# A change to a kernel

A Trainium2 kernel in raw Bass. Each change is traced through the code before it is run; then its result is given, and at the end why.

## The inputs

From the reference program:

~~~python
D_MODEL = 1024
BATCH = 1
SEQ = 512
DEPTH = 1
MIX_A = D_MODEL // 2
MIX_B = D_MODEL - MIX_A
CHUNK = 128
A_GROUPS = 4
A_GROUP_DIM = MIX_A // A_GROUPS
B_HEAD_DIM = 64
B_HEADS = MIX_B // B_HEAD_DIM
LORA_W = 64
LORA_A = 64
LORA_G = 160
RWKV_COLS = 3 * MIX_B + LORA_W + LORA_A + LORA_G
IN_COLS = 2 * MIX_A + RWKV_COLS
FFN_HIDDEN = ((8 * D_MODEL + 3 * 256 - 1) // (3 * 256)) * 256
ALPHA = (2 * DEPTH) ** 0.25
BETA = (8 * DEPTH) ** -0.25
LN_EPS = 1e-5
GN_EPS = 64e-5
D_MIX = D_MODEL
D_NSA = D_MIX // 2
D_CONV = D_MIX - D_NSA
HEAD_DIM = 64
N_HEADS = D_NSA // HEAD_DIM
N_KV = 2
REP = N_HEADS // N_KV
KV_W = N_KV * HEAD_DIM
N_GATES = 3 * N_HEADS
D_IN = D_NSA + 6 * KV_W + N_GATES + 3 * D_CONV
L_CMP = 32
S_CMP = 16
L_SLC = 64
N_SEL = 16
WINDOW = 512
Q_BLOCK = 128
CMP_HIDDEN = 256
CONV_W = 3
D_FF = 2816
N_BUCKETS = 32
MAX_DIST = 128
RMS_EPS = 1e-6
NEG = -1e30
FORCE_BONUS = 1e4
_drawn_inputs = setup_inputs
def setup_inputs(seed=0):
    out = dict(first_inputs(seed))
    for name, value in second_inputs(seed + 1).items():
        if name != "x":
            out[name + "_2"] = value
    return out
def setup_inputs(seed=0):
    import zlib
    import numpy as np
    out = dict(_drawn_inputs(seed))
    spreads = {}
    factors = {'b_ada': 2.867,
     'sg_ln_g': 8.0,
     'sg_ln_b': 38.459,
     'b_s': 4.264,
     'w_up': 7.739,
     'a0': 8.0,
     'k_k': 36.487,
     'k_a': 8.0,
     'lnx_g': 8.0,
     'lnx_b': 40.588,
     'pe_cmp_k_2': 3.769}
    for name, (base, spread) in spreads.items():
        noise = np.random.default_rng([zlib.crc32(name.encode()), seed]).standard_normal(out[name].shape)
        drawn = base * np.exp(spread * noise) if base else spread * noise
        out[name] = jnp.asarray(drawn.astype(out[name].dtype))
    for name, factor in factors.items():
        out[name] = (out[name] * factor).astype(out[name].dtype)
    return out
~~~

## The kernel

This version passes the check below. Parts that the changes do not touch are left out, as marked.

~~~python
import math
import numpy as np
import concourse.bass as bass
from concourse import mybir
F32 = mybir.dt.float32
F32R = mybir.dt.float32r
ACT = mybir.ActivationFunctionType
ALU = mybir.AluOpType
AX_X = mybir.AxisListType.X
P = 128
SEQ = 512
TT = SEQ // P
DM = 1024
KC = DM // P
# ... lines 15 to 17 left out
CH = 32
NCH = P // CH
FFN = 2816
FT = FFN // P
# ... lines 22 to 48 left out
        at, n = CONSTS[name]
# ... lines 50 to 55 left out
    half = (j // 16) == (i // 16)
# ... lines 57 to 73 left out
    win = [("lora0", ((lora, 256),)), ("lora1", ((lora + 160, 128),))]
# ... lines 75 to 91 left out
    for part, name in ((1, "cg"), (2, "xt"), (0, "bg")):
# ... lines 93 to 98 left out
UNITS = weight_units()
UNIT_AT = {u[0]: n for n, u in enumerate(UNITS)}
UNIT_SIZE = [u[3] * sum(w for _, w in u[4]) for u in UNITS]
UNIT_START = [sum(UNIT_SIZE[:n]) for n in range(len(UNITS) + 1)]
SPLIT_UNITS = [n for n, u in enumerate(UNITS) if u[1] != "w_ada"]
# ... lines 104 to 110 stand in the diff
    def done(self, ins, sem=None):
        sem = self.own if sem is None else sem
        self.count[sem.name] = self.count.get(sem.name, 0) + 1
        ins.then_inc(sem, 1)
        self.last = (sem, self.count[sem.name])
    def settle(self):
        self.eng.wait_ge(*self.last)
    def step(self, ins, sem=None):
        self.done(ins, sem)
        self.settle()
class Banks:
    def __init__(self):
        self.fills = [0] * 8
        self.drains = {"dve": [0] * 8, "act": [0] * 8}
        self.of = {}
        self.turn = 0
        self.shared = range(4, 8)
    def add(self, name, bank=None, dve=0, act=0, unit=None):
# ... lines 129 to 131 left out
        before = {e: self.drains[e][bank] for e in self.drains}
# ... lines 133 to 136 left out
        after = {e: self.drains[e][bank] for e in self.drains}
        self.of[name] = (bank, self.fills[bank] if unit is None else SPLIT_AT[UNIT_AT[unit]] + 1, before, after,
                         unit is not None)
def plan_banks():
    b = Banks()
    turn = [0]
    def dense(name, drains):
        pair = 2 * (turn[0] % 2)
        turn[0] += 1
        for j, drain in enumerate(drains):
            b.add((name, j), pair + j, unit=name if j == len(drains) - 1 else None, **drain)
    def dense_rows(name, last_unit, act=0):
# ... lines 149 to 156 left out
        dense(name, drains=[dict(dve=1, act=1)] * (1 if name == "lora1" else 2))
        if name == "lora0":
            b.add("bias", act=1)
        for step in EARLY.get(name, ()):
            plan_prep(b, *step)
    for name in ("pv0", "pv1", "pu0", "pu1"):
        dense(name, drains=[dict(act=1)] * 2)
        for step in EARLY.get(name, ()):
            plan_prep(b, *step)
    b.shared = range(8)
    for kind, *args in CHUNK_SCHEDULE:
# ... lines 168 to 184 left out
            for h in range(2):
                b.add(("y", args[0], h), dve=1)
# ... lines 187 to 199 stand in the diff
                            ("bonus", 13, dict(dve=1)), ("g", 13, dict(act=1))):
        if at == part:
# ... lines 202 to 248 left out
        for n, (stage, q) in enumerate(STAGE_ORDER):
# ... lines 250 to 260 left out
    for n, step in enumerate(chain):
# ... lines 262 to 267 left out
    for part in range(7):
        order += [("norm", 2, part), ("norm", 3, part)]
        if part in (1, 2, 3, 4, 5):
# ... lines 271 to 280 left out
FIRST_UNITS = ("cmp", "q0", "q1", "slc", "win", "gates")
# ... lines 282 to 284 left out
    return [(st, slot - lag) for st, lag in (("scores", 0), ("turn2", 2), ("values", 3))
            if 0 <= slot - lag < len(ITEMS)]
# ... lines 287 to 295 stand in the diff
            kv = "k" if name == "q1" else "v"
            if name == "win":
                b.add(("turn_v", "slc"), act=1)
# ... lines 299 to 302 left out
    for n, name in enumerate(SLOT_UNITS):
        dense(name, drains=[dict(act=1) if name[:2] == "cg" else dict(dve=1)] * 2)
# ... lines 305 to 307 left out
                b.add((st, item), **(dict(act=1) if by_act else dict(dve=1)))
# ... lines 309 to 316 stand in the diff
def build(nc, src, out):
# ... lines 318 to 321 left out
    def place(name, shape, dt=F32, at=None):
        size = (4 * int(np.prod(shape[1:])) + 31) // 32 * 32
        if at is None:
            at = byte["at"]
            byte["at"] += size
        t = nc.alloc_sbuf_tensor_at(name, list(shape), dt, offset=at)
        return t, at + size
# ... lines 329 to 333 left out
    act_at = byte["at"]
    slots_at = act_at - 2 * SPLIT * 8192
    act_hi, _ = place("act_hi", [P, KC, SEQ], F32R)
    act_lo, _ = place("act_lo", [P, KC, SEQ], F32R)
    xres, _ = place("xres", [P, TT, DM])
    acc, _ = place("acc", [P, 2 * DM])
    pc, _ = place("params", [P, N_COLS])
    omu, _ = place("one_minus_mu", [P, N_MU])
    oka, _ = place("one_minus_ka", [P, 4])
    affine, _ = place("affine", [P, 4, KC])
    modc, _ = place("mod_columns", [P, 2 * KC])
    ident, _ = place("ident", [P, P])
    bd64, _ = place("bd64", [P, P])
    stats, _ = place("stats", [P, 2, 6])
    mv, _ = place("mean_var", [P, TT, 2])
    rstd, _ = place("rstd", [P, TT])
    ones, _ = place("ones", [P, 1])
    bias4, _ = place("bias4", [4, SEQ])
# ... lines 352 to 387 left out
    h_temp, _ = place("h_temp", [P, 2, SEQ], F32, pair_at + 12288)
    rps = [operands[q]["ar"][:, 0, :] for q in range(2)]
    squares_y, turned_y = ([operands[q][n] for q in range(2)] for n in ("kt", "bt"))
    row_a, _ = place("row_a", [P, DM], F32, pair_at)
    row_b, _ = place("row_b", [P, DM], F32, pair_at + 4096)
# ... lines 393 to 396 left out
    relb, _ = place("relb", [P, N_HEADS], F32, z)
# ... lines 398 to 421 left out
    hid_hi, e1 = place("hid_hi", [P, FT, SEQ], F32R, arena)
    hid_lo, e1 = place("hid_lo", [P, FT, SEQ], F32R, e1)
    assert e1 <= nc.sbuf_usable_end, (e1, nc.sbuf_usable_end)
    nxt = arena
    xn2, _ = place("xn2", [P, TT, DM], F32, nxt)
# ... lines 427 to 433 left out
    gate = here("gate", [P, TT, 24])
# ... lines 435 to 456 left out
    row3, z = place("row3", [P, DM], F32, arena + 4 * TT * DM)
    rms_t, z = place("rms_t", [P, DM], F32, z)
    rms_t3, _ = place("rms_t3", [P, DM], F32, z)
    row4, z = place("row4", [P, DM], F32, act_at)
    rms_t2, z = place("rms_t2", [P, DM], F32, z)
    rms_t4, _ = place("rms_t4", [P, DM], F32, z)
    squares, z = place("squares", [P, 2 * TT], F32, byte["small"])
    x_sums, _ = place("x_sums", [P, TT], F32, z)
# ... lines 465 to 467 left out
    drained = {"dve": [sem(f"dve_drained{i}") for i in range(8)],
               "act": [sem(f"act_drained{i}") for i in range(8)]}
    raw_landed = [sem(f"raw_landed{i}") for i in range(RAW)]
    hi_ready, lo_ready, unit_used, ada_used = sem("hi_ready"), sem("lo_ready"), sem("unit_used"), sem("ada_used")
    act_step, dve_step, pool_step = sem("act_step"), sem("dve_step"), sem("pool_step")
    load = {n: sem(f"load_{n}") for n in ("x", "params", "consts", "masks", "gmlp", "rows0", "rows1", "rows2",
                                          "bias", "out", "rel", "tabs", "w1", "strip0", "strip", "rows3", "rows4")}
    S = {n: sem(n) for n in ("silu_c", "future_ready", "ada_used_pe", "ada_scaled", "xn_ready", "affine1", "h_hi", "h_lo", "shift_ready", "lora_ready",
                             "kk_raw", "kk_sq", "cs_ready", "exp_ready", "minus_ready", "r_ready", "ep_ready", "rows_free", "root_ready", "inverse_ready", "norm_root", "prep_ready",
                             "operands_ready", "u_ready", "wst_ready", "pv_ready", "pv_std", "pv_root", "gelu_ready",
                             "r0_ready", "zero_ready", "y_centred", "y_sq", "y_var", "y_norm", "yb_ready",
                             "y_hi", "y_lo", "y_lo_last", "gates_ready", "var1", "root1", "xn2_ready", "affine2", "hid_hi_ready",
                             "hid_ready", "var2", "root2", "x_ready", "x_ready_last", "x_ready2", "offset_ready", "normal_ready", "ss3", "root3", "xn3_ready", "xn3_first", "grow_ready", "strip_ready", "blk_ready", "hc_ready", "low_ready",
                             "zeroed", "cmp_scaled", "exp_done", "gate_ready", "o_ready", "upper_free", "y2_hi", "y2_lo", "squares_ready",
                             "rms_ready", "rms_root", "x_rms_ready", "x_rms_root", "x_inverse", "conv1_ready", "gelu2", "prod2", "hid2_hi", "hid2_lo", "out_ready", "keys_part", "weight_ready")}
    def job(name):
        return bank_of[name]
    def bank(name):
        return banks[job(name)[0]]
    def claim(pe, name):
        b, _, before, _, _ = job(name)
        for e in ("dve", "act"):
            if before[e]:
                pe.wait_ge(drained[e][b], before[e])
    def full_sem(name):
        b, n, _, _, by_unit = job(name)
        return (unit_used if by_unit else filled[b]), n
    def await_full(eng, name):
        eng.wait_ge(*full_sem(name))
# ... lines 497 to 502 stand in the diff
    def drain(name, by):
        return drained[by][job(name)[0]]
    def raw_ready(eng, n):
        eng.wait_ge(raw_landed[n % RAW], 16 * (n // RAW + 1))
    def col(name, j=0):
        return pc[:, COLS[name] + j:COLS[name] + j + 1]
# ... lines 509 to 514 left out
    def head_of(h):
        return slice(h * HD, (h + 1) * HD)
    def piece(t, c):
        return slice(t * P + c * CH, t * P + (c + 1) * CH)
# ... lines 519 to 534 stand in the diff
            a.done(act.activation(values[:].rearrange("p t d -> p (t d)"), bank(("turn_v", name))[:], ACT.Copy),
                   drain(("turn_v", name), "act"))
        def compress(kv):
            j = "kv".index(kv)
# ... lines 539 to 588 left out
        for n, name in enumerate(SLOT_UNITS):
            convert()
            for slot in slots_of(n):
# ... lines 592 to 599 left out
                if 0 <= slot < len(ITEMS):
# ... lines 601 to 604 left out
                    else:
                        a.step(act.activation(scores[x][:, 0:w], scores[x][:, 0:w], ACT.Exp, bias=low[:, x:x + 1],
                                              scale=-1.0, accum_out=den[:, x:x + 1]), S["exp_done"])
# ... lines 608 to 621 left out
        for k in range(PAIRS):
            await_full(act, ("turn_o", k))
            a.done(act.activation(act_hi[:, k, :], bank(("turn_o", k))[:], ACT.Copy), drain(("turn_o", k), "act"))
        act.dma_start(row3[:], src["mix_post"].partition_broadcast(P)).then_inc(load["rows3"], 16)
        def squares_of_rows(stage, e, t, temp):
            if t < TT:
                for j in range(2):
                    await_full(act, (stage, t, j))
                    a.step(act.activation(temp[:, 0:SEQ], bank((stage, t, j))[:], ACT.Square,
                                          accum_out=squares[:, 2 * t + j:2 * t + j + 1]), drain((stage, t, j), "act"))
            if t > 0 and t <= TT:
                act.wait_ge(S["rms_ready"], TT * e + t)
# ... lines 634 to 650 stand in the diff
            name = f"up2_{m}"
            pair = [acc[:, SEQ * (2 * (m % 2) + j):SEQ * (2 * (m % 2) + j) + SEQ] for j in range(2)]
# ... lines 653 to 660 left out
        for n in range(FT // 2):
            convert()
            if n == 0:
                await_full(act, (f"up2_{FT - 1}", 1))
# ... lines 665 to 674 stand in the diff
            if j:
                await_full(dve, ("hidden", "k"))
            for g in range(N_KV):
                rows = slice(HD * g, HD * g + HD)
# ... lines 679 to 781 left out
        for k in range(PAIRS):
            await_full(dve, ("turn_o", k))
            await_drained(dve, ("turn_o", k), "act")
            tt(act_lo[:, k, :], bank(("turn_o", k))[:], act_hi[:, k, :].bitcast(F32), ALU.subtract, sem=drain(("turn_o", k), "dve"))
        def mean_square(stage, t):
            for j in range(2):
                await_drained(dve, (stage, t, j), "act")
            tt(rstd[:, t:t + 1], squares[:, 2 * t:2 * t + 1], squares[:, 2 * t + 1:2 * t + 2], ALU.add)
            ts(rstd[:, t:t + 1], rstd[:, t:t + 1], 1.0 / DM, RMS_EPS, ALU.mult, ALU.add, sem=S["rms_ready"])
        def add_rms(stage, e, t, row, temp, sem):
            dve.wait_ge(S["rms_root"], TT * e + t + 1)
            d.step(V.reciprocal(rstd[:, t:t + 1], rstd[:, t:t + 1]))
            for j in range(2):
                h = slice(SEQ * j, SEQ * j + SEQ)
                stt(temp[:, h], bank((stage, t, j))[:], rstd[:, t:t + 1], row[:, h], ALU.mult, ALU.mult,
# ... lines 797 to 812 stand in the diff
            for j in range(2):
# ... lines 814 to 820 left out
            tt(pair[1], pair[1], pair[0], ALU.mult, sem=S["prod2"])
            dve.wait_ge(S["hid2_hi"], m + 1)
            tt(hid_lo[:, m, :], pair[1], hid_hi[:, m, :].bitcast(F32), ALU.subtract, sem=S["hid2_lo"])
        dve.wait_ge(load["rows4"], 16)
        for s in range(TT + 1):
            if s < TT:
# ... lines 827 to 834 stand in the diff
            pe.wait_ge(load["tabs"], 32)
            pe.wait_ge(S["blk_ready"], 8 * (j + 1))
            claim(pe, ("hidden", kv))
# ... lines 838 to 855 left out
        def gates_features():
            (hi, lo), w = next_unit("gates")
            claim(pe, ("gates", 0))
            for k in range(KC):
                mm = three(bank(("gates", 0))[0:24, :], (hi[:, k, :], lo[:, k, :]), (act_hi[:, k, :], act_lo[:, k, :]),
                           k == 0, k == KC - 1)
            mm.then_inc(full_sem(("gates", 0))[0], 1)
        def turn_v(name):
            last = 1 if name != "gates" else 0
            await_drained(pe, (name, last), "act")
            claim(pe, ("turn_v", name))
            n = 24 if name == "gates" else P
# ... lines 868 to 880 stand in the diff
                compress("k" if name == "q1" else "v")
        turn_v("win")
        turn_v("gates")
# ... lines 884 to 924 left out
        for k in range(PAIRS):
            claim(pe, ("turn_o", k))
            await_drained(pe, ("values", len(ITEMS) - 1), "dve")
            for t in range(TT):
                mm = pe.transpose(bank(("turn_o", k))[:, tok(t)], o[:, t, P * k:P * k + P], ident[:])
            fill(("turn_o", k), mm)
# ... lines 931 to 939 stand in the diff
    W_IN1 = ("lora0", "lora1", "k0", "k1", "r0", "r1", "v0", "v1", "pv0", "pv1", "pu0", "pu1")
    CHUNK_TILES = ((0, 1), (2, 3))
    def finish(sp):
        for t in range(TT):
            sp.wait_ge(S["out_ready"], t + 1)
            sp.dma_start(out[0, tok(t), :], xres[:, t, :]).then_inc(load["out"], 16)
        sp.wait_ge(load["out"], 16 * TT)
    @block.sync
    def _(sp):
        sp.dma_start(pc[:], src["params"]).then_inc(load["params"], 16)
        at, n = CONSTS["ident"]
        sp.dma_start(ident[:], const("ident")).then_inc(load["consts"], 16)
# ... lines 952 to 973 left out
        def times(out, x, y, sem=None):
# ... lines 975 to 1002 left out
    def _(pool):
        o = Order(pool, pool_step)
        def split(units):
            for n in units:
                i, size = SPLIT_AT[n], UNIT_SIZE[n]
                pool.wait_ge(hi_ready, i + 1)
                pool.tensor_tensor(wlo[i % SPLIT][:, :size], raw[n % RAW][:, :size], whi[i % SPLIT][:, :size],
                                   ALU.subtract).then_inc(lo_ready, 1)
# ... lines 1011 to 1023 left out
        for kind, *args in CHUNK_SCHEDULE:
# ... lines 1025 to 1038 left out
            elif kind == "mixer" and args[0] < 2:
                part, at, n = ((uT, 0, 4), (vT, 4, 2))[args[0]]
                pool.wait_ge(S["y_hi"], args[0] + 1)
                o.step(pool.tensor_tensor(act_lo[:, at:at + n, :], part[:, 0:n, :], act_hi[:, at:at + n, :].bitcast(F32),
                                          ALU.subtract), S["y_lo"])
                if args[0] == 0:
# ... lines 1045 to 1056 stand in the diff
        at = [0]
        def convert():
            i = at[0]
            at[0] += 1
            if i == len(SPLIT_UNITS):
                return
            n = SPLIT_UNITS[i]
            raw_ready(act, n)
            if i >= SPLIT:
                act.wait_ge(unit_used, i - SPLIT + 1)
            a.done(act.activation(whi[i % SPLIT][:, :UNIT_SIZE[n]], raw[n % RAW][:, :UNIT_SIZE[n]], ACT.Copy),
                   hi_ready)
        act.wait_ge(load["params"], 16)
        a.done(act.activation(pc[:, COLS["c"]:COLS["c"] + KC], pc[:, COLS["c"]:COLS["c"] + KC], ACT.Silu), S["silu_c"])
        act.wait_ge(S["var1"], 1)
        a.done(act.activation(rstd[:], rstd[:], ACT.Sqrt), S["root1"])
        def normalise(n, t, sem):
            act.wait_ge(S["offset_ready"], TT * n + t + 1)
            a.done(act.activation(xres[:, t, :], xres[:, t, :], ACT.Identity, bias=mv[:, t, 0:1], scale=rstd[:, t:t + 1]), sem)
        for t in range(TT):
            normalise(0, t, S["xn_ready"])
        def affine_hi(stage, part):
            if isinstance(part, str):
# ... lines 1080 to 1084 left out
            act.wait_ge(S["affine1"], part // 2 + 1)
            for k in range(KC):
                await_full(act, (stage, k))
                a.done(act.activation(act_hi[:, k, :], bank((stage, k))[:], ACT.Identity,
                                      bias=affine[:, part + 1, k:k + 1], scale=affine[:, part, k:k + 1]),
# ... lines 1090 to 1244 left out
        for kind, *args in CHUNK_SCHEDULE:
# ... lines 1246 to 1255 left out
            elif kind == "mod_rows":
                await_full(act, ("mod_rows", *args))
                a.done(act.activation(acc[:, SEQ * args[0]:SEQ * args[0] + SEQ], bank(("mod_rows", *args))[:], ACT.Copy),
# ... lines 1259 to 1277 stand in the diff
            name = f"up1_{m}"
            await_full(act, (name, 0))
            a.done(act.activation(acc[:, 0:SEQ], bank((name, 0))[:], ACT.Silu), drain((name, 0), "act"))
            await_drained(act, (name, 1), "dve")
# ... lines 1282 to 1323 stand in the diff
        V = dve
        counts = {"ada": 0}
        def ts(out, in0, s1, s2=None, op0=ALU.mult, op1=None, sem=None):
            d.step(V.tensor_scalar(out, in0, s1, s2, op0, op1) if op1 is not None else
                   V.tensor_scalar(out, in0, s1, None, op0), sem)
        def tt(out, a, b, op, sem=None):
            d.step(V.tensor_tensor(out, a, b, op), sem)
        def stt(out, a, s, b, op0, op1, sem=None):
            d.step(V.scalar_tensor_tensor(out=out, in0=a, scalar=s, in1=b, op0=op0, op1=op1), sem)
# ... lines 1333 to 1346 left out
        def offset(t):
            stt(mv[:, t, 0:1], mv[:, t, 0:1], -1.0, rstd[:, t:t + 1], ALU.mult, ALU.mult, sem=S["offset_ready"])
        def normalise():
            ts(rstd[:], mv[:, :, 1], LN_EPS, op0=ALU.add, sem=S["var1"])
            dve.wait_ge(S["root1"], 1)
            d.step(V.reciprocal(rstd[:], rstd[:]))
            for t in range(TT):
                offset(t)
        def affine_row(t, g, b, sem=None):
# ... lines 1356 to 1368 left out
                tt(act_lo[:, k, :], full, act_hi[:, k, :].bitcast(F32), ALU.subtract, sem=S["h_lo"])
        def mod_columns(sums, part, g, b, sh, sc, sem=None):
# ... lines 1371 to 1374 left out
            tt(affine[:, part + 1, :], affine[:, part + 1, :], modc[:, 0:KC], ALU.add, sem=S["affine1"])
# ... lines 1376 to 1395 left out
        def shifted(name, j, dest, mu, sem=None):
# ... lines 1397 to 1461 left out
        def add(name, o, x, y):
            d.done(V.tensor_tensor(o, x, y, ALU.add), drain(name, "dve"))
# ... lines 1464 to 1542 left out
        for kind, *args in CHUNK_SCHEDULE:
# ... lines 1544 to 1561 left out
            elif kind == "mixer" and args[0] >= 2:
                n = args[0]
                dve.wait_ge(S["y_hi"], n + 1)
                tt(act_lo[:, 4 + n, :], vT[:, n, :], act_hi[:, 4 + n, :].bitcast(F32), ALU.subtract, sem=S["y_lo_last"])
        def residual(stage, t, gate, temp):
            for j in range(2):
                h = slice(SEQ * j, SEQ * j + SEQ)
                await_full(dve, (stage, t, j))
                tt(temp[:, h], bank((stage, t, j))[:], gate[:, h], ALU.mult, sem=drain((stage, t, j), "dve"))
            stt(xres[:, t, :], xres[:, t, :], ALPHA, temp[:], ALU.mult, ALU.add)
            layer_stats(t, xres[:, t, :])
            ts(rstd[:, t:t + 1], mv[:, t, 1:2], LN_EPS, op0=ALU.add, sem=S["var1"])
        def inverse(n, t):
# ... lines 1575 to 1596 stand in the diff
            await_drained(dve, (name, 0), "act")
            tt(acc[:, SEQ:2 * SEQ], bank((name, 1))[:], acc[:, 0:SEQ], ALU.mult, sem=drain((name, 1), "dve"))
            dve.wait_ge(S["hid_hi_ready"], m + 1)
            tt(hid_lo[:, m, :], acc[:, SEQ:2 * SEQ], hid_hi[:, m, :].bitcast(F32), ALU.subtract, sem=S["hid_ready"])
            if m < TT:
# ... lines 1602 to 1625 stand in the diff
        def three(o, l, r, first, last):
            pe.matmul(o, l[0], r[0], start=first, stop=False)
            pe.matmul(o, l[0], r[1], start=False, stop=False)
            return pe.matmul(o, l[1], r[0], start=False, stop=last)
        def next_unit(name):
            i = used[0]
            used[0] += 1
            n = SPLIT_UNITS[i]
            assert UNITS[n][0] == name, (UNITS[n][0], name)
            pe.wait_ge(lo_ready, i + 1)
            kc = UNITS[n][3]
            w = UNIT_SIZE[n] // kc
            return [x[i % SPLIT][:, :kc * w].rearrange("p (k n) -> p k n", k=kc) for x in (whi, wlo)], w
        def dense_feature(name, blocks, beside=None, stage=None, upper_first=False):
            (hi, lo), w = next_unit(name)
            def product(j, k, step=None):
                step = k if step is None else step
                c = slice(P * j, P * j + P)
                return three(bank((name, j))[:], (hi[:, k, c], lo[:, k, c]), (act_hi[:, k, :], act_lo[:, k, :]),
                             step == 0, step == KC - 1)
            if stage is not None:
# ... lines 1647 to 1656 stand in the diff
                            mm.then_inc(full_sem((name, j))[0], 1)
# ... lines 1658 to 1670 left out
        def dense_token(name, per_bank):
            (hi, lo), w = next_unit(name)
            for j in range(TT // per_bank):
# ... lines 1674 to 1679 left out
                mm.then_inc(full_sem((name, j))[0], 1)
        def rows_product(stage, n, n_units, weights, parts, t, k, turned=False):
            (hi, lo), (hi_in, lo_in) = weights, parts
            for j in range(2):
                c, f = slice(SEQ * j, SEQ * j + SEQ), 2 * ((n + 2) % 4 if turned else n) + k
                last = n == n_units - 1 and k == 1
                mm = three(bank((stage, t, j))[:], (hi_in[:, f, tok(t)], lo_in[:, f, tok(t)]),
                           (hi[:, k, c], lo[:, k, c]), n == k == 0, last)
                if last:
# ... lines 1689 to 1695 stand in the diff
                if n == n_units - 1:
                    order = [(t, k) for t in range(TT) for k in range(2)]
                elif n == 0 or early:
                    tiles = (TT - 1,) if early else range(TT)
                    order = [(t, k) for k in range(2) for t in tiles]
                if ready is not None and n in ready:
                    pe.wait_ge(*ready[n])
                for t, k in order:
                    if n == k == 0:
                        for j in range(2):
                            claim(pe, (stage, t, j))
# ... lines 1707 to 1712 stand in the diff
            mm.then_inc(filled[job(name)[0]], 1)
        def turn_x(stage, ready, source=xres, features=range(KC), tiles=range(TT)):
            for k in features:
                claim(pe, (stage, k))
            for n, t in enumerate(tiles):
                pe.wait_ge(ready[0], ready[1] + n + 1)
                for k in features:
                    mm = pe.transpose(bank((stage, k))[:, tok(t)], source[:, t, P * k:P * k + P], ident[:])
                    if n == TT - 1:
                        mm.then_inc(filled[job((stage, k))[0]], 1)
# ... lines 1723 to 1735 left out
        def fill(name, mm):
            mm.then_inc(filled[job(name)[0]], 1)
# ... lines 1738 to 1786 left out
            def product(o, l, r, start=True, stop=True):
                return pe.matmul(o, l, r, start=start, stop=stop)
# ... lines 1789 to 1957 left out
        for kind, *args in CHUNK_SCHEDULE:
# ... lines 1959 to 1975 left out
                mod_rows(*args)
# ... lines 1977 to 1988 stand in the diff
    c = lambda v: np.asarray(v).reshape(-1, P).T
# ... lines 1990 to 2005 left out
    parts = []
    for _, matrix, row, tiles, ranges in UNITS:
# ... lines 2008 to 2034 left out
~~~

## The check

Each version is built for the chip and then run in the instruction-level simulator with its race detector on. The run must end, and the outputs must be finite and agree with the reference within bounds. A version can fail by a data race, a semaphore race, a deadlock, NaN or inf, wrong values, a read of memory that it has not written, or a refusal by the build. The simulator fills memory that was never written with NaN and refuses most reads of bytes that still belong to an earlier tile.

## Change 1, to the kernel above

~~~diff
--- before.py
+++ after.py
@@ -104,7 +104,7 @@
 SPLIT_AT = {n: i for i, n in enumerate(SPLIT_UNITS)}
 ADA_PE = (1, 4)
 RAW, SPLIT = 3, 2
-TILE_ORDER = ((0, 1, 3, 2), (0, 1, 2, 3))
+HALF = SEQ // 2
 class Order:
     def __init__(self, eng, own):
         self.eng, self.own, self.count, self.last = eng, own, {}, None
@@ -187,13 +187,18 @@
         elif kind == "norm" and args[1] == 6:
             b.add(("yt", args[0]), act=1)
     b.shared = range(4, 8)
+    def turned_halves(stage, **drains):
+        pair = 2 * (turn[0] % 2)
+        for i, bank in enumerate((pair, pair + 1, 2 - pair, 3 - pair)):
+            b.add((stage, 0, i), bank, **drains)
+        for i in range(KC // 2):
+            b.add((stage, 1, i), KC // 2 + i, **drains)
     dense_rows("mix1", "out1_3")
-    for k in range(KC):
-        b.add(("h2", k), k, dve=1, act=1)
+    turned_halves("h2", dve=2, act=2)
     for m in range(FT):
         dense(f"up1_{m}", drains=[dict(act=1), dict(dve=1)])
     dense_rows("ff1", f"down1_{FT // 2 - 1}")
-    plan_second(b, dense, dense_rows)
+    plan_second(b, dense, dense_rows, turned_halves)
     return b.of
 def plan_prep(b, p, part):
     for name, at, drain in (("z", 0, dict(act=1)), ("a", 0, dict(act=1)), ("kk", 6, dict(dve=1)),
@@ -287,9 +292,8 @@
 def n_keys(item):
     br, _, i = ITEMS[item]
     return (P // S_CMP) * i + P // S_CMP - 1 if br == "cmp" else P * (i + 1)
-def plan_second(b, dense, dense_rows):
-    for k in range(KC):
-        b.add(("h3", k), k, dve=1, act=1)
+def plan_second(b, dense, dense_rows, turned_halves):
+    turned_halves("h3", dve=2, act=2)
     for name in FIRST_UNITS:
         dense(name, drains=[dict(act=1)] * (1 if name == "gates" else 2))
         if name in ("q1", "win"):
@@ -309,8 +313,7 @@
     for k in range(PAIRS):
         b.add(("turn_o", k), act=1, dve=1)
     dense_rows("mix2", "out2_3", act=1)
-    for k in range(KC):
-        b.add(("h4", k), k, dve=1, act=1)
+    turned_halves("h4", dve=2, act=2)
     for m in range(FT):
         dense(f"up2_{m}", drains=[dict(act=1, dve=1)] * 2)
     dense_rows("ff2", f"down2_{FT // 2 - 1}", act=1)
@@ -497,6 +500,11 @@
     def await_drained(eng, name, by):
         b, _, _, after, _ = job(name)
         eng.wait_ge(drained[by][b], after[by])
+    def await_part(eng, name, by, n):
+        b, _, before, _, _ = job(name)
+        eng.wait_ge(drained[by][b], before[by] + n)
+    def half_of(x, k):
+        return x[:, HALF * (k % 2):HALF * (k % 2) + HALF]
     def drained_at(name, by):
         b, _, _, after, _ = job(name)
         return drained[by][b], after[by]
@@ -519,16 +527,15 @@
     def const(name):
         at, n = CONSTS[name]
         return src["consts"][:, at:at + n]
-    row2_a, a2 = place("row2_a", [P, DM], F32, act_at)
+    row2_a, a2 = place("row2_a", [P, DM], F32, e1 - FT * SEQ * 4)
     row2_b, a2 = place("row2_b", [P, DM], F32, a2)
     mixed2, a2 = place("mixed2", [P, DM], F32, a2)
     mixed, _ = place("mixed", [P, DM], F32, arena)
-    def second_act(act, a, convert, affine_hi, square_x, root_x, scaled_x):
+    def second_act(act, a, convert, affine_half, square_x, root_x, scaled_x):
         act.wait_ge(load["strip0"], 16)
         act.dma_start(strip[:], bass.AP(scratch.tensor, P - 1, [[GRID - 1, P], [P * GRID, N_HEADS], [1, SEQ]])).then_inc(load["strip"], 16)
         act.dma_start(w2k[:], src["w2k"]).then_inc(load["tabs"], 16)
         act.dma_start(w2v[:], src["w2v"]).then_inc(load["tabs"], 16)
-        affine_hi("h3", "nmp")
         act.dma_start(w1[:], src["w1"][0]).then_inc(load["w1"], 16)
         def turned(name, values):
             await_full(act, ("turn_v", name))
@@ -634,17 +641,31 @@
                 a.done(act.activation(rstd[:, t - 1:t], rstd[:, t - 1:t], ACT.Sqrt), S["rms_root"])
         for n in range(3):
             convert()
-        for s in range(TT + 4):
-            squares_of_rows("mix2", 0, s, rms_t)
-            if 0 <= s - 2 < TT:
-                square_x(1, s - 2)
-            if 0 <= s - 3 < TT:
-                root_x(1, s - 3)
-            if 0 <= s - 4 < TT:
-                scaled_x(1, s - 4)
-            if s in (1, TT):
+        def squares_of_tile(t):
+            for j in range(2):
+                await_full(act, ("mix2", t, j))
+                a.step(act.activation(rms_t[:, 0:SEQ], bank(("mix2", t, j))[:], ACT.Square,
+                                      accum_out=squares[:, 2 * t + j:2 * t + j + 1]), drain(("mix2", t, j), "act"))
+        def root_of_tile(t):
+            act.wait_ge(S["rms_ready"], t + 1)
+            a.done(act.activation(rstd[:, t:t + 1], rstd[:, t:t + 1], ACT.Sqrt), S["rms_root"])
+        for half in range(2):
+            t, u = 2 * half, 2 * half + 1
+            squares_of_tile(t)
+            root_of_tile(t)
+            squares_of_tile(u)
+            square_x(1, t)
+            root_of_tile(u)
+            root_x(1, t)
+            if half == 0:
                 convert()
-        affine_hi("h4", "nfp")
+            scaled_x(1, t)
+            square_x(1, u)
+            root_x(1, u)
+            scaled_x(1, u)
+            affine_half("h4", half, "nfp")
+            if half == 0:
+                convert()
         for m in range(FT):
             if m:
                 convert()
@@ -665,10 +686,8 @@
                 act.dma_start(row4[:], src["ffn_post"].partition_broadcast(P)).then_inc(load["rows4"], 16)
         for s in range(TT + 1):
             squares_of_rows("ff2", 1, s, rms_t2)
-    def second_dve(dve, d, ts, tt, stt, affine_lo, x_mean_square, inverse_x):
+    def second_dve(dve, d, ts, tt, stt, affine_lo_half, x_mean_square, inverse_x):
         V = dve
-        temp4 = acc[:].rearrange("p (a n) -> p a n", a=4)
-        affine_lo("h3", "nmp", temp4)
         def windows(kv):
             j = "kv".index(kv)
             pe_at = COLS["pe_" + kv]
@@ -797,16 +816,17 @@
                     sem=drain((stage, t, j), "dve"))
             tt(xres[:, t, :], xres[:, t, :], temp[:], ALU.add, sem)
         dve.wait_ge(load["rows3"], 16)
-        for s in range(TT + 4):
-            if s < TT:
-                mean_square("mix2", s)
-            if 0 <= s - 1 < TT:
-                add_rms("mix2", 0, s - 1, row3, rms_t3, S["x_ready2"])
-            if 0 <= s - 2 < TT:
-                x_mean_square(1, s - 2)
-            if 0 <= s - 3 < TT:
-                inverse_x(1, s - 3)
-        affine_lo("h4", "nfp", temp4)
+        for half in range(2):
+            t, u = 2 * half, 2 * half + 1
+            mean_square("mix2", t)
+            add_rms("mix2", 0, t, row3, rms_t3, S["x_ready2"])
+            mean_square("mix2", u)
+            x_mean_square(1, t)
+            add_rms("mix2", 0, u, row3, rms_t3, S["x_ready2"])
+            inverse_x(1, t)
+            x_mean_square(1, u)
+            inverse_x(1, u)
+            affine_lo_half("h4", half, "nfp")
         for m in range(FT):
             name = f"up2_{m}"
             pair = [acc[:, SEQ * (2 * (m % 2) + j):SEQ * (2 * (m % 2) + j) + SEQ] for j in range(2)]
@@ -827,8 +847,7 @@
                 mean_square("ff2", s)
             if s:
                 add_rms("ff2", 1, s - 1, row4, rms_t4, S["out_ready"])
-    def second_pe(pe, three, next_unit, dense_feature, dense_token, dense_rows, turn_x, fill):
-        turn_x("h3", (S["xn3_first"], 0), xn2, tiles=TILE_ORDER[0])
+    def second_pe(pe, three, next_unit, dense_feature, dense_token, dense_rows, dense_halves, fill):
         def compress(kv):
             j = "kv".index(kv)
             pe.wait_ge(load["w1"], 16 * (j + 1))
@@ -868,13 +887,12 @@
             for t in range(TT):
                 mm = pe.transpose(bank(("turn_v", name))[:, n * t:n * t + n], before_turn[name][0:n, tok(t)], ident[0:n, 0:n])
             fill(("turn_v", name), mm)
-        for name in FIRST_UNITS:
-            if name in ("slc", "win"):
+        dense_halves(FIRST_UNITS[:2], "h3", xn2, (S["xn3_first"], 0))
+        for n, name in enumerate(FIRST_UNITS):
+            if name == "gates":
+                gates_features()
+            elif n >= 2:
                 dense_feature(name, 2)
-            elif name == "gates":
-                gates_features()
-            else:
-                dense_feature(name, 2, stage="h3" if name == FIRST_UNITS[0] else None)
             if name == "win":
                 turn_v("slc")
             if name in ("q1", "win"):
@@ -931,9 +949,9 @@
         dense_rows("mix2", "out2", 4, (act_hi, act_lo),
                    ready={0: (S["y2_lo"], 2), 1: (S["y2_lo"], 4), 2: drained_at(("turn_o", 1), "dve"),
                           3: drained_at(("turn_o", 3), "dve")}, turned=True)
-        turn_x("h4", (S["xn3_ready"], 0), xn2)
-        for m in range(FT):
-            dense_feature(f"up2_{m}", 2, stage=None if m else "h4")
+        dense_halves(("up2_0", "up2_1"), "h4", xn2, (S["xn3_ready"], 0))
+        for m in range(2, FT):
+            dense_feature(f"up2_{m}", 2)
         dense_rows("ff2", "down2", FT // 2, (hid_hi, hid_lo),
                    ready={n: (S["hid2_lo"], 2 * n + 2) for n in range(FT // 2)})
     block = ctx.enter_context(nc.Block())
@@ -1045,12 +1063,14 @@
                     split(SPLIT_UNITS[len(W_IN1):len(W_IN1) + 2])
         split(SPLIT_UNITS[len(W_IN1) + 2:SPLIT_AT[UNIT_AT["cmp"]]])
         second = SPLIT_AT[UNIT_AT["cmp"]]
-        for t in range(TT - 1):
-            pool.wait_ge(load["rows2"], 32)
-            pool.wait_ge(S["normal_ready"], t + 1)
+        pool.wait_ge(load["rows2"], 32)
+        for n, t in enumerate((0, 2)):
+            pool.wait_ge(S["normal_ready"], n + 1)
             o.step(pool.tensor_tensor(xres[:, t, :], xres[:, t, :], row2_a[:], ALU.mult))
             o.step(pool.tensor_tensor(xres[:, t, :], xres[:, t, :], row2_b[:], ALU.add), S["x_ready"])
-        split(SPLIT_UNITS[second:])
+            if n == 0:
+                split(SPLIT_UNITS[second:second + 2])
+        split(SPLIT_UNITS[second + 2:])
     @block.scalar
     def _(act):
         a = Order(act, act_step)
@@ -1259,19 +1279,33 @@
                        drain(("mod_rows", *args), "act"))
         act.dma_start(row_a[:], src["ln1_g"].partition_broadcast(P)).then_inc(load["rows1"], 16)
         act.dma_start(row_b[:], src["ln1_b"].partition_broadcast(P)).then_inc(load["rows1"], 16)
-        for n in range(3):
+        for n in range(2):
             convert()
+        def affine_half(stage, half, part):
+            for k in range(KC):
+                name = (stage, half, k // 2)
+                await_full(act, name)
+                to, of = act_hi[:, k, HALF * half:HALF * half + HALF], half_of(bank(name), k)
+                if isinstance(part, str):
+                    ins = act.activation(to, of, ACT.Copy, scale=col(part, k))
+                else:
+                    ins = act.activation(to, of, ACT.Identity, bias=affine[:, part + 1, k:k + 1], scale=affine[:, part, k:k + 1])
+                a.done(ins, drain(name, "act"))
         def root_of_variance(n):
             t = (n - 1) % TT
             act.wait_ge(S["var1"], n + 1)
             a.done(act.activation(rstd[:, t:t + 1], rstd[:, t:t + 1], ACT.Sqrt), S["root1"])
-        for s in range(TT + 1):
-            if s < TT:
-                root_of_variance(1 + s)
-            if s:
-                normalise(1, s - 1, S["xn_ready"])
-        convert()
-        affine_hi("h2", 2)
+        act.wait_ge(S["affine1"], 2)
+        for half in range(2):
+            root_of_variance(1 + 2 * half)
+            root_of_variance(2 + 2 * half)
+            normalise(1, 2 * half, S["xn_ready"])
+            if half == 0:
+                convert()
+            normalise(1, 2 * half + 1, S["xn_ready"])
+            affine_half("h2", half, 2)
+            if half == 0:
+                convert()
         def ffn_first(m):
             if m:
                 convert()
@@ -1282,42 +1316,43 @@
             a.done(act.activation(hid_hi[:, m, :], acc[:, SEQ:2 * SEQ], ACT.Copy), S["hid_hi_ready"])
         for m in range(FT):
             ffn_first(m)
-        for n in range(FT // 2):
+        for n in range(FT // 2 - 1):
             convert()
-            if n == 0:
-                await_full(act, (f"up1_{FT - 1}", 1))
+            if n == 2:
+                act.wait_ge(unit_used, SPLIT_AT[UNIT_AT["down1_2"]] + 1)
                 act.dma_start(row2_a[:], src["ln2_g"].partition_broadcast(P)).then_inc(load["rows2"], 16)
                 act.dma_start(row2_b[:], src["ln2_b"].partition_broadcast(P)).then_inc(load["rows2"], 16)
         def square_x(e, t):
             if e:
                 act.wait_ge(S["x_ready2"], t + 1)
-            elif t < TT - 1:
-                act.wait_ge(S["x_ready"], t + 1)
+            elif t % 2 == 0:
+                act.wait_ge(S["x_ready"], t // 2 + 1)
             else:
-                act.wait_ge(S["x_ready_last"], 1)
+                act.wait_ge(S["x_ready_last"], t // 2 + 1)
             a.done(act.activation(xn2[:, t, :], xres[:, t, :], ACT.Square, accum_out=x_sums[:, t:t + 1]),
                    S["squares_ready"])
         def root_x(e, t):
-            act.wait_ge(S["x_rms_ready"], TT * e + TILE_ORDER[e].index(t) + 1)
+            act.wait_ge(S["x_rms_ready"], TT * e + t + 1)
             a.done(act.activation(x_sums[:, t:t + 1], x_sums[:, t:t + 1], ACT.Sqrt), S["x_rms_root"])
         def scaled_x(e, t):
             act.wait_ge(S["x_inverse"], t + 1)
             a.done(act.activation(xn2[:, t, :], xres[:, t, :], ACT.Copy, scale=x_sums[:, t:t + 1]), S["xn3_ready"])
-        for t in range(TT - 1):
-            root_of_variance(1 + TT + t)
-            if t:
-                normalise(2, t - 1, S["normal_ready"])
-        normalise(2, TT - 2, S["normal_ready"])
-        square_x(0, 0)
-        root_of_variance(1 + TT + TT - 1)
-        for t in TILE_ORDER[0][1:]:
-            square_x(0, t)
-            if t == 1:
-                root_x(0, 0)
-            root_x(0, t)
-            if t == 3:
+        for half in range(2):
+            first = 2 * half
+            root_of_variance(1 + TT + first)
+            if half:
+                normalise(2, first, S["normal_ready"])
                 convert()
-        second_act(act, a, convert, affine_hi, square_x, root_x, scaled_x)
+                root_of_variance(2 + TT + first)
+            else:
+                root_of_variance(2 + TT + first)
+                normalise(2, first, S["normal_ready"])
+                convert()
+            for t in (first, first + 1):
+                square_x(0, t)
+                root_x(0, t)
+            affine_half("h3", half, "nmp")
+        second_act(act, a, convert, affine_half, square_x, root_x, scaled_x)
     @block.vector
     def _(dve):
         d = Order(dve, dve_step)
@@ -1575,22 +1610,36 @@
             dve.wait_ge(S["root1"], n + 1)
             d.step(V.reciprocal(rstd[:, t:t + 1], rstd[:, t:t + 1]))
         def x_mean_square(e, t):
-            dve.wait_ge(S["squares_ready"], TT * e + TILE_ORDER[e].index(t) + 1)
+            dve.wait_ge(S["squares_ready"], TT * e + t + 1)
             ts(x_sums[:, t:t + 1], x_sums[:, t:t + 1], 1.0 / DM, RMS_EPS, ALU.mult, ALU.add, sem=S["x_rms_ready"])
         def inverse_x(e, t):
-            dve.wait_ge(S["x_rms_root"], TT * e + TILE_ORDER[e].index(t) + 1)
+            dve.wait_ge(S["x_rms_root"], TT * e + t + 1)
             d.step(V.reciprocal(x_sums[:, t:t + 1], x_sums[:, t:t + 1]), S["x_inverse"] if e else None)
             if not e:
                 ts(xn2[:, t, :], xres[:, t, :], x_sums[:, t:t + 1], sem=S["xn3_first"])
+        def affine_lo_half(stage, half, part, temp=None):
+            for k in range(KC):
+                name, to = (stage, half, k // 2), slice(HALF * half, HALF * half + HALF)
+                await_part(dve, name, "act", k % 2 + 1)
+                of, hi, lo = half_of(bank(name), k), act_hi[:, k, to].bitcast(F32), act_lo[:, k, to]
+                if isinstance(part, str):
+                    stt(lo, of, col(part, k), hi, ALU.mult, ALU.subtract, sem=drain(name, "dve"))
+                    continue
+                full = temp[:, k % 2, 0:HALF]
+                ts(full, of, affine[:, part, k:k + 1], affine[:, part + 1, k:k + 1], ALU.mult, ALU.add, sem=drain(name, "dve"))
+                tt(lo, full, hi, ALU.subtract, sem=S["h_lo"])
         await_drained(dve, ("mod_rows", 3), "act")
-        for s in range(TT + 1):
-            if s < TT:
-                residual("mix1", s, acc[:, 0:DM], mixed)
-            if s:
-                t = s - 1
-                inverse(1 + t, t)
-                offset(t)
-        affine_lo("h2", 2, h_temp)
+        for half in range(2):
+            t, u = 2 * half, 2 * half + 1
+            if half == 0:
+                residual("mix1", t, acc[:, 0:DM], mixed)
+            residual("mix1", u, acc[:, 0:DM], mixed)
+            for x in (t, u):
+                inverse(1 + x, x)
+                offset(x)
+            if half == 0:
+                residual("mix1", 2, acc[:, 0:DM], mixed)
+            affine_lo_half("h2", half, 2, h_temp)
         for m in range(FT):
             name = f"up1_{m}"
             await_full(dve, (name, 1))
@@ -1602,24 +1651,29 @@
                 dve.wait_ge(load["rows1"], 32)
                 affine_row(m, row_a, row_b)
         dve.wait_ge(load["rows2"], 32)
-        gate, last = acc[:, DM:2 * DM], TT - 1
-        for t in range(last):
-            residual("ff1", t, gate, mixed2)
-            for n in ((), (0,), (1, 2))[t]:
-                inverse(1 + TT + n, n)
-                offset(n)
-        residual("ff1", last, gate, mixed2)
-        stt(xres[:, last, :], xres[:, last, :], mv[:, last, 0:1], row2_a[:], ALU.subtract, ALU.mult)
-        inverse(1 + TT + last, last)
-        stt(xres[:, last, :], xres[:, last, :], rstd[:, last:last + 1], row2_b[:], ALU.mult, ALU.add, sem=S["x_ready_last"])
-        x_mean_square(0, 0)
-        x_mean_square(0, 1)
-        inverse_x(0, 0)
-        inverse_x(0, 1)
-        for t in TILE_ORDER[0][2:]:
-            x_mean_square(0, t)
-            inverse_x(0, t)
-        second_dve(dve, d, ts, tt, stt, affine_lo, x_mean_square, inverse_x)
+        gate = acc[:, DM:2 * DM]
+        def second_norm(t):
+            stt(xres[:, t, :], xres[:, t, :], mv[:, t, 0:1], row2_a[:], ALU.subtract, ALU.mult)
+            inverse(1 + TT + t, t)
+            stt(xres[:, t, :], xres[:, t, :], rstd[:, t:t + 1], row2_b[:], ALU.mult, ALU.add, sem=S["x_ready_last"])
+        residual("ff1", 0, gate, mixed2)
+        for half in range(2):
+            t, u = 2 * half, 2 * half + 1
+            residual("ff1", u, gate, mixed2)
+            if half == 0:
+                inverse(1 + TT + t, t)
+                offset(t)
+            second_norm(u)
+            for x in (t, u):
+                x_mean_square(0, x)
+                inverse_x(0, x)
+            if half == 0:
+                residual("ff1", 2, gate, mixed2)
+            affine_lo_half("h3", half, "nmp")
+            if half == 0:
+                inverse(1 + TT + 2, 2)
+                offset(2)
+        second_dve(dve, d, ts, tt, stt, affine_lo_half, x_mean_square, inverse_x)
     @block.tensor
     def _(pe):
         used = [0]
@@ -1647,10 +1701,7 @@
                 for j in range(blocks):
                     claim(pe, (name, j))
                 for k in range(KC):
-                    if stage in ("h1", "h2"):
-                        pe.wait_ge(S["h_lo"], KC * (int(stage[1]) - 1) + k + 1)
-                    else:
-                        await_drained(pe, (stage, k), "dve")
+                    pe.wait_ge(S["h_lo"], k + 1)
                     for j in range(blocks):
                         mm = product(j, k)
                         if k == KC - 1:
@@ -1689,7 +1740,8 @@
                     mm.then_inc(full_sem((stage, t, j))[0], 1)
             return mm
         def dense_rows(stage, unit, n_units, parts, begun=None, ready=None, turned=False):
-            for n in range(n_units):
+            halves = stage != "ff2"
+            for n in range(n_units - 2 if halves else n_units):
                 early = begun is not None and n < len(begun)
                 weights = begun[n] if early else next_unit(f"{unit}_{n}")[0]
                 order = [(t, k) for k in range(2) for t in range(TT)]
@@ -1707,6 +1759,59 @@
                     mm = rows_product(stage, n, n_units, weights, parts, t, k, turned)
                 if n < n_units - 1:
                     mm.then_inc(unit_used, 1)
+            if not halves:
+                return
+            last_two = {}
+            for n, tiles in ((n_units - 2, (0, 1, 2)), (n_units - 1, (0, 1)), (n_units - 2, (3,)), (n_units - 1, (2, 3))):
+                if n not in last_two:
+                    last_two[n] = next_unit(f"{unit}_{n}")[0]
+                    if ready is not None and n in ready:
+                        pe.wait_ge(*ready[n])
+                for t in tiles:
+                    for k in range(2):
+                        mm = rows_product(stage, n, n_units, last_two[n], parts, t, k, turned)
+                if tiles == (3,):
+                    mm.then_inc(unit_used, 1)
+        def turn_half(stage, half, source, ready):
+            for i in range(KC // 2):
+                claim(pe, (stage, half, i))
+            for t in range(2):
+                pe.wait_ge(ready[0], ready[1] + 2 * half + t + 1)
+            for i in range(KC // 2):
+                for k in (2 * i, 2 * i + 1):
+                    for t in range(2):
+                        at = HALF * (k % 2) + P * t
+                        mm = pe.transpose(bank((stage, half, i))[:, at:at + P], source[:, 2 * half + t, P * k:P * k + P], ident[:])
+                fill((stage, half, i), mm)
+        def dense_halves(names, stage, source, ready):
+            weights = []
+            for half in range(2):
+                turn_half(stage, half, source, ready)
+                to = slice(HALF * half, HALF * half + HALF)
+                for u, name in enumerate(names):
+                    if half == 0:
+                        weights.append(next_unit(name)[0])
+                        for j in range(2):
+                            claim(pe, (name, j))
+                    hi, lo = weights[u]
+                    def product(j, k):
+                        c = slice(P * j, P * j + P)
+                        mm = three(bank((name, j))[:, to], (hi[:, k, c], lo[:, k, c]), (act_hi[:, k, to], act_lo[:, k, to]),
+                                   k == 0, k == KC - 1)
+                        if half and k == KC - 1:
+                            mm.then_inc(full_sem((name, j))[0], 1)
+                    if u:
+                        for j in range(2):
+                            for k in range(KC):
+                                product(j, k)
+                        continue
+                    for k in range(KC):
+                        if stage == "h2":
+                            pe.wait_ge(S["h_lo"], KC * (half + 1) + k + 1)
+                        else:
+                            await_part(pe, (stage, half, k // 2), "dve", k % 2 + 1)
+                        for j in range(2):
+                            product(j, k)
         def columns(name):
             for j in range(2 * KC):
                 mm = pe.matmul(bank(name)[:, j:j + 1], acc[:, P * j:P * j + P], ones[:], start=False, stop=j == 2 * KC - 1)
@@ -1977,12 +2082,12 @@
             elif kind == "out1":
                 out1(*args)
         dense_rows("mix1", "out1", 4, (act_hi, act_lo), begun, {2: (S["y_lo"], 2), 3: (S["y_lo_last"], 2)})
-        turn_x("h2", (S["xn_ready"], TT))
-        for m in range(FT):
-            dense_feature(f"up1_{m}", 2, stage=None if m else "h2")
+        dense_halves(("up1_0", "up1_1"), "h2", xres, (S["xn_ready"], TT))
+        for m in range(2, FT):
+            dense_feature(f"up1_{m}", 2)
         dense_rows("ff1", "down1", FT // 2, (hid_hi, hid_lo),
                    ready={n: (S["hid_ready"], 2 * n + 2) for n in range(FT // 2)})
-        second_pe(pe, three, next_unit, dense_feature, dense_token, dense_rows, turn_x, fill)
+        second_pe(pe, three, next_unit, dense_feature, dense_token, dense_rows, dense_halves, fill)
     ctx.close()
 def lay_out(inputs):
     x = {k: np.asarray(v) for k, v in inputs.items()}
~~~

### Trace

1. The hunks in order.
- `TILE_ORDER` goes and `HALF = 256` comes.
- `turned_halves` plans h2, h3 and h4 in 8 banks, two features to a bank, with dve=2 and act=2.
- `await_part` and `half_of` are new.
- `row2_a`, `row2_b` and `mixed2` move from `act_at` to the start of `hid_lo`.
- `second_act` and `second_dve` run the mix2 tail and h4 by halves, and `second_pe` h3 and h4.
- Pool normalises tiles 0 and 2 only, and splits two units between them.
- ACT and DVE run the mix1 and ff1 tails by halves. This touches `var1`, `root1`, `offset_ready`, `normal_ready`, `x_ready`, `x_ready_last`, `squares_ready`, `x_rms_ready`, `x_rms_root` and `xn3_first`.
- PE gets a reordered end of `dense_rows`, plus `turn_half` and `dense_halves`.

2. Aliasing of the moved rows. `hid_lo` is 22 slices of 2048 bytes. `row2_a` covers slices 0–1, `row2_b` 2–3 and `mixed2` 4–5, which are read by down1_0, down1_1 and down1_2 (`f = 2n + k`). The DMA waits for `unit_used` at `SPLIT_AT[UNIT_AT["down1_2"]] + 1`, and DVE writes `mixed2` only after `load["rows2"]` reaches 32. The down1 readers are therefore finished. Other tensors placed in that range of the arena are on left-out lines.

3. Do the last two units of `dense_rows` stall? For ff1 the main loop runs units 0–8, then comes 9 on tiles 0–2, 10 on 0–1, 9 on 3, and 10 on 2–3. Unit 10 is converted once unit 8 is used, so both fit in SPLIT = 2. Unit 9 increments `unit_used` after tile 3, before unit 10 ends, so the count stays in unit order. `hid_ready` is still awaited, at 20 and 22.

4. Does `dense_halves` starve for weights? It holds up1_0 and up1_1 through both halves, so ACT must convert both before half 1. The Pool lines show out1_0 and out1_1 split inside the schedule. The two converts then make out1_2 and out1_3, the half-0 converts make up1_0 and up1_1, and `ffn_first(1)` makes up1_2, which needs up1_0 used. The old total 3 + 1 + 21 + 11 + 1 = 37 equals the new 2 + 2 + 21 + 10 + 2. cmp is converted in ff1 half 0 and q0 in half 1, after `normalise(2, 2, ...)`. The count itself closes.

5. PSUM flags. Half 1 starts a second group in the same bank with `start=True`. The Trainium skill's PSUM page says this clears bits and not data, and half 0's group is already complete there. Half 0's sums survive.

6. Two engines on one bank. ACT issues k=0 and k=1 of a bank with only `await_full`, and DVE starts on k=0 at `await_part(dve, name, "act", 1)`. ACT's read of k=1 and DVE's read of k=0 may overlap in one bank. The same PSUM page counts ScalarE-read against VectorE-read in one bank and quadrant as a collision. Both are reads of disjoint columns, so nothing printed shows whether the race check reports it. This stays a possible finding.

7. The mix1 tail by numbers. The first layer norm leaves `var1` = 1, `root1` = 1 and `offset_ready` = 4, because `normalise()` on DVE calls `offset(t)` four times. In mix1, residuals 0 and 1 give `var1` = 3 and ACT's two roots give `root1` = 3. `offset(0)` and `offset(1)` give 5 and 6, which meet `normalise(1, t)`'s waits TT + t + 1 = 5 and 6. After residuals 2 and 3, offsets 7 and 8 meet the waits 7 and 8. `xn_ready` reaches 8, matching `turn_half`'s 5 to 8. `h_lo` runs 9–16 and 17–24, as PE awaits. The printed handshakes complete with `offset_ready` = 8.

8. The ff1 tail, half 0. Residuals 0 and 1 give `var1` = 7. ACT's `root_of_variance(5)` and `(6)` wait for 6 and 7 and raise `root1` to 7. DVE runs `inverse(5, 0)` and `offset(0)`, so `offset_ready` = 9, and `normalise(2, 0, ...)` waits for 4*2 + 0 + 1 = 9. `second_norm(1)` uses `row2_a` and `row2_b` on DVE and signals `x_ready_last` = 1; it has no `offset`. Pool gives `x_ready` = 1. Squares, roots and inverses for tiles 0 and 1 pair up at counts 1 and 2. `xn3_first` = 2 lets PE turn half 0.

9. The ff1 tail, half 1. Is tile 2's offset count what ACT expects? After `affine_lo_half("h3", 0, "nmp")`, DVE runs `inverse(1 + TT + 2, 2)`, met because `root_of_variance(7)` sees `var1` = 8, and then `offset(2)`. That is only the second `offset` of this norm, so `offset_ready` = 10. ACT calls `normalise(2, first, S["normal_ready"])` with first = 2. The unchanged body is `act.wait_ge(S["offset_ready"], TT * n + t + 1)` = 4*2 + 2 + 1 = 11. The old code called `offset` for tiles 0, 1 and 2, reaching 11; the new code sends tile 1 through `second_norm`, which never increments it.

10. Could another increment arrive? The printed calls to `offset` give 4 + 4 + 2 = 10. Extra hidden increments before mix1 would have let the earlier exact waits 5 to 8 pass early, so they are not to be expected. DVE goes on to `residual("ff1", 3, ...)` and then `second_norm(3)`, whose `inverse(8, 3)` waits for `root1` = 9. ACT raises that only in `root_of_variance(2 + TT + first)`, after the stuck `normalise` and `convert`. DVE therefore stops.

11. What follows. Pool, in `split(SPLIT_UNITS[second:second + 2])`, waits for the `hi_ready` of q0, whose convert stands behind the same ACT wait. PE waits in `next_unit("q0")`. All four engines are held by the missing eleventh increment.

12. The mix2 and h4 counts. `rms_ready` t + 1, `x_ready2` t + 1, `squares_ready` 4 + t + 1 and `x_inverse` t + 1 follow tile order on both engines, and the five converts end at up2_1. No further fault shows there, though the run does not get that far.

13. Weighing. The shared-bank reads of step 6 come earlier but depend on timing and on what the check counts. The wait for 11 against a final 10 holds on every schedule and stops ACT, then DVE, Pool and PE. The forecast is a hang in the second half of the ff1 tail.

Verdict before the run: it deadlocks (chance of passing: 4 in 100).

### Result

The version failed with a data race.

~~~text
PsumBankConflict: PSUM bank conflict (core 0): DVE READ(bank0) and the earlier Activation READ(bank0) both use PSUM bank 0, partitions 0-31, and nothing orders them: the earlier instruction is Activation instruction #207 and engine DVE is only synchronized with Activation instructions through #206.
Prior Instruction I-1196 : ACT Activation wait:S[filled0]>=32 out=[dt.float32r@act_hi_56_set+512:[[4096, 128], [1, 256]]] in=[dt.float32@bank0_set+256:[[512, 128], [1, 256]], dt.float32@affine_63_set+25:[[32, 128], [1, 1]], dt.float32@affine_63_set+17:[[32, 128], [1, 1]], 0] func=ActivationFunctionType.Identity  update:S[act_drained0]++1
Current Instruction I-3344 : DVE TensorScalarPtr wait:S[act_drained0]>=18 out=[dt.float32@h_temp_110_set:[[1024, 128], [1, 256]]] in=[dt.float32@bank0_set:[[512, 128], [1, 256]], dt.float32@affine_63_set+16:[[32, 128], [1, 1]], dt.float32@affine_63_set+24:[[32, 128], [1, 1]]] op0=AluOpType.mult reverse0=False op1=AluOpType.add reverse1=False apply_transpose=False is_tensor_scalar_addr=False is_scalar_tensor_tensor=False is_tensor_tensor_scan=False negate_second_output=False  update:S[dve_drained0]++1
~~~

## Trying a fix

Step 6: Activation #207 reads `bank0` at +256 (k=1); DVE's k=0 wait, `act_drained0` >= 18, covers only #206. `affine_lo_half` must await both reads of each bank. Step 9 names a second fault: `normalise(2, 2, ...)` awaits 11 where `offset_ready` ends at 10; mended too.

~~~diff
--- before.py
+++ after.py
@@ -1092,5 +1092,5 @@
         a.done(act.activation(rstd[:], rstd[:], ACT.Sqrt), S["root1"])
         def normalise(n, t, sem):
-            act.wait_ge(S["offset_ready"], TT * n + t + 1)
+            act.wait_ge(S["offset_ready"], TT * n + (t // 2 if n == 2 else t) + 1)
             a.done(act.activation(xres[:, t, :], xres[:, t, :], ACT.Identity, bias=mv[:, t, 0:1], scale=rstd[:, t:t + 1]), sem)
         for t in range(TT):
@@ -1621,5 +1621,5 @@
             for k in range(KC):
                 name, to = (stage, half, k // 2), slice(HALF * half, HALF * half + HALF)
-                await_part(dve, name, "act", k % 2 + 1)
+                await_drained(dve, name, "act")
                 of, hi, lo = half_of(bank(name), k), act_hi[:, k, to].bitcast(F32), act_lo[:, k, to]
                 if isinstance(part, str):
~~~

DVE now reads a bank only after ACT's second read; ACT's `affine_half` waits only for PE's fills there, so no cycle arises. The `offset_ready` waits become 9 and 10 for tiles 0 and 2, as the calls of `offset` give. What remains open is the code behind this stop: tensors on left-out lines that may share the arena with the moved `row2_a`, `row2_b` and `mixed2`, and the bank order of `dense_rows`. Chance of passing: 77 in 100.

The patched version passed the check.

The run confirms that the patched version passes with both edits; neither edit was tested alone, and it was not run on a chip. `await_drained` cures the bank fault for h2, h3 and h4 through one shared line. It gives up the overlap of DVE's even-feature read with ACT's odd-feature read of the same bank. The `offset_ready` edit cures the hang by recount. The change by halves stays whole.

## Why change 1 failed

The rule is per PSUM bank and 32-partition quadrant: two engines' accesses to one bank in the same quadrant need an order between them, two reads of disjoint columns included. The message applies it, and the Trainium skill's PSUM page gives it. Before the change h2, h3 and h4 had one feature per bank with act=1, so one ACT drain was the last.

A wait for at least a count needs that many increments from code that does not itself depend on the wait. `TT * n + t + 1` assumed an `offset` call for every earlier tile, which the old ff1 tail made.

A chip would be harmed if the two reads overlap. The same page measured ScalarE-read with VectorE-read in one bank and quadrant, disjoint columns included, as raising `PSUM_COLLISION`, and it states that colliding readers mostly get wrong data. Not run on a chip here.

The trace in hindsight. Step 6 found the exact pair but closed with "nothing printed shows whether the race check reports it". The check compares what is ordered, not what happens to overlap in time: `await_part` with 1 leaves ACT's k=1 read unordered on every schedule. The cited PSUM page names reads against reads and disjoint columns, and the check lists a data race as a failure kind. Step 13 then ranked it as timing-dependent, below a hang in the ff1 tail, although step 6's access comes earlier, in h2.

Steps 8 to 10 recount correctly. The hang itself was never seen in a run, since the race stopped the first one. Step 7's statement that the handshakes complete holds for semaphores. Step 12's "No further fault shows there" overlooks that h4 goes through the same `affine_lo_half`.

To carry over. When two engines access one PSUM bank in the same 32-partition quadrant, check that each access of one is ordered before or after each access of the other, reads of other columns included. A partial drain count does not order the accesses that come after those it counts.
